# A change to a kernel

A Trainium2 kernel in raw Bass. Each change is traced through the code before it is run; then its result is given, and at the end why.

## The inputs

From the reference program:

~~~python
D_MODEL = 1024
BATCH = 1
SEQ = 256
DEPTH = 2
HEAD_DIM = 64
N_FOX = 6
N_DSA = 5
N_SB = 5
N_IDX_HEADS = 8
IDX_DIM = 64
TOPK_MAX = 256
N_MEM = 256
N_CA_HEADS = 4
CA_HEAD_DIM = 128
D_FF = 2816
ROPE_THETA = 10000.0
Q_BLOCK = 128
NORM_EPS = 1e-6
N_BRANCH = 3
HALF_STEP = 0.5
FGATE_BIAS_OFFSET = 3.0
FOX_W = N_FOX * HEAD_DIM
DSA_W = N_DSA * HEAD_DIM
SB_W = N_SB * HEAD_DIM
CA_W = N_CA_HEADS * CA_HEAD_DIM
IN_SPLITS = (3 * FOX_W, N_FOX, 3 * DSA_W, N_IDX_HEADS * IDX_DIM, IDX_DIM, N_IDX_HEADS, 3 * SB_W, N_BRANCH * D_MODEL)
D_IN = 3 * FOX_W + N_FOX + 3 * DSA_W + N_IDX_HEADS * IDX_DIM + IDX_DIM + N_IDX_HEADS + 3 * SB_W + N_BRANCH * D_MODEL
MIX_WIDTH = D_MODEL
SSD_HEADS = 8
SSD_HEAD_DIM = 64
SSD_INNER = SSD_HEADS * SSD_HEAD_DIM
SSD_GROUPS = 2
SSD_STATE = 128
SSD_CONV = 4
SSD_CHUNK = 256
SSD_XBC = SSD_INNER + 2 * SSD_GROUPS * SSD_STATE
SC_HEADS = 4
SC_HEAD_DIM = 64
SC_WIDTH = SC_HEADS * SC_HEAD_DIM
SC_CONV = 3
NSA_HEADS = 4
NSA_HEAD_DIM = 64
def setup_inputs(seed=0):
    out = dict(first_inputs(seed))
    for name, value in second_inputs(seed + 1).items():
        if name != "x":
            out[name + "_2"] = value
    return out
def setup_inputs(seed=0):
    import zlib
    import numpy as np
    out = dict(_drawn_inputs(seed))
    spreads = {}
    factors = {'ca_norm': 6.855,
     'mem_norm': 6.093,
     'ssd_d_2': 5.052,
     'ssd_norm_w_2': 3.205,
     'cmp_k_pos_2': 64.0,
     'cmp_v_pos_2': 28.475,
     'ffn_norm_w_2': 3.147,
     'ffn_conv_b_2': 3.199,
     'final_norm_w_2': 8.691,
     'ffn2_norm': 3.374}
    for name, (base, spread) in spreads.items():
        noise = np.random.default_rng([zlib.crc32(name.encode()), seed]).standard_normal(out[name].shape)
        drawn = base * np.exp(spread * noise) if base else spread * noise
        out[name] = jnp.asarray(drawn.astype(out[name].dtype))
    for name, factor in factors.items():
        out[name] = (out[name] * factor).astype(out[name].dtype)
    return out
~~~

## The kernel

This version passes the check below. Parts that the changes do not touch are left out, as marked.

~~~python
import numpy as np
import concourse.bass as bass
from concourse import mybir
import itertools
from contextlib import ExitStack
F32 = mybir.dt.float32
I32 = mybir.dt.int32
ALU = mybir.AluOpType
ACT = mybir.ActivationFunctionType
AX = mybir.AxisListType
P = 128
D = 1024
S = 256
T = S // P
C = D // P
# ... lines 16 to 95 left out
    def value(self, name):
        return self.n.get(name, 0)
class Banks:
    def __init__(self, n, where):
        self.n, self.where, self.queue = n, where, [(b, None) for b in range(4)]
# ... lines 101 to 105 left out
    def first(self, these):
        self.count(len(self.queue))
        self.queue.sort(key=lambda entry: these.index(entry[0]) if entry[0] in these else len(these))
# ... lines 109 to 112 left out
        b, _ = self.queue.pop(0)
# ... lines 114 to 124 left out
        self.queue = [(b, r) for b, r in self.queue if b < 4]
        return sorted(last.items())
    def set_free(self, queue):
        self.count(len(self.queue))
        self.queue = queue
    def all_free(self):
        self.count(len(self.queue))
        self.queue = [(b, None) for b, _ in self.queue]
    def released(self, name="dve_released"):
        return self.n.value(name) + sum(r == name for _, r in self.queue)
def build(nc, io, out, plan, found):
    const_at, _ = constants()
    n_const = sum(w for _, w in const_at.values())
    ctx = ExitStack()
    with ctx:
# ... lines 140 to 144 left out
        xg = sb("xg", [P, C, S])
        hT = sb("hT", [P, C, S])
        memN = sb("memN", [P, C, S])
        rbc = sb("rbc", [P, S])
# ... lines 149 to 152 left out
        arena = sb("arena", [P, 11100])
# ... lines 154 to 162 left out
        a4 = sb("a4", [P, 4, S])
        b4 = sb("b4", [P, 4, S])
# ... lines 165 to 167 left out
        bank = [ctx.enter_context(nc.psum_tensor(f"bank{i}", [P, 512], F32)) for i in range(8)]
# ... lines 169 to 174 left out
        class Carve:
            def __init__(self, t, at=0):
                self.t, self.at = t, at
            def __call__(self, *dims):
                w = int(np.prod(dims))
                v = self.t[:, self.at:self.at + w]
                self.at += w
                assert self.at <= self.t.shape[1]
                if len(dims) == 2:
                    return v.rearrange("p (a b) -> p a b", b=dims[1])
                if len(dims) == 3:
                    return v.rearrange("p (a b c) -> p a b c", b=dims[1], c=dims[2])
                return v
# ... lines 188 to 202 left out
        ca = Carve(arena)
# ... lines 204 to 212 left out
        ca = Carve(arena)
        cqT, ckT, cv, coT = ca(CA_H, S), ca(CA_H, S), ca(T, CA_W), ca(CA_H, S)
        value_parts = [ca(3, P) for _ in range(2)]
        ca = Carve(arena)
# ... lines 217 to 231 left out
        ca = Carve(arena)
        sums = [ca(4, 512) for _ in range(3)]
        out_rows = ca(T, D)
        ups, up_parts = ca(4, S), ca(2, S)
        ca = Carve(arena, 3 * 4 * 512)
        mem_rows, mem_sq = ca(T, D), ca(T, D)
        ang = mem_sq.rearrange("p t (f s) -> p t f s", s=S)[:, :, 0:2, :]
        trn = mem_sq.rearrange("p t (f s) -> p t f s", s=S)[:, :, 2:4, :]
        posf = ca(S)
        gate_places = {name: v_.rearrange("p (k two) s -> p k (two s)", two=2)
                       for name, v_ in (("xg", xg[:, :, :]), ("gates", gates[:, 16:24, :]), ("scores", ixs))}
        exp_warm = sb("exp_warm", [P, 1])
        gate_aside = [a4[:, :, :].rearrange("p a b -> p (a b)")[:, 3 * P * k:3 * P * (k + 1)] for k in range(2)]
# ... lines 245 to 250 stand in the diff
        head_places = [cg(4, 512) for _ in range(2)]
        head_kept = [e4[:, 0:2, :], a4[:, 2:4, :]]
        head_aside = e4[:, 2:4, :].rearrange("p a b -> p (a b)")
        cw = Carve(work, T * CA_H * S)
        memory_t = [cw(4, P) for _ in range(4)]
        cg = Carve(g3)
        mem_sums = [cg(4, 512) for _ in range(3)]
        Th = work[:, 22 * S:22 * S + 2048].rearrange("p (i c s) -> p i c s", i=4, s=P)
        snaps = [t_[:, :, :].rearrange("p a b -> p (a b)").rearrange("p (i s) -> p i s", s=P) for t_ in (dmask, topw)]
        cs_ = Carve(small)
        ms, rstd, nhalf = cs_(2), cs_(2), cs_(2)
# ... lines 262 to 273 left out
        sem = {name: ctx.enter_context(nc.semaphore(name)) for name in (
            [f"weights_in{r}" for r in range(RING)]
            + ["ident_in", "x_in0", "x_in1", "consts_in",
# ... lines 277 to 290 left out
               "xg_ready",
# ... lines 292 to 297 left out
               "gate_tapped", "up_raw", "up_tapped", "conv_done", "silu_done", "up_convolved", "up_summed",
               "sums_made", "pair_read", "pair_staged", "product_done", "snapped", "t_ready", "tg_ready", "turn_done", "turn_kept",
               "halves_turned", "turned_used", "keys_turned", "keys_doubled", "kv_doubled",
# ... lines 301 to 307 stand in the diff
               "gate_ready",
               "mem_squared", "mem_rstd_done", "mem_scaled", "mem_ready", "memg_ready", "memt_ready", "weighed",
# ... lines 310 to 316 left out
        where = {}
# ... lines 318 to 357 left out
        SETS = ((4, 3, 2), (5, 6, 7))
        FIRST_SET = (0, 3, 2)
        def ffn_banks(f, early):
            return [bank[k][:, 0:P] for k in (FIRST_SET if f == early == 0 else SETS[f % 2])]
# ... lines 362 to 370 stand in the diff
            return gains[:, 16 * i + 8 * l + c:16 * i + 8 * l + c + 1]
        def gain2(l, at, c=0):
# ... lines 373 to 383 left out
        def tok_parts(cols):
            parts, a = [], 0
            for o, w, _ in cols:
                parts.append((a, o, w))
# ... lines 388 to 394 left out
            return w[:, 0:js, 0, 0, :], w[:, 0:js, 1, 0, :], w[:, 0:js, 0, 1, :], w[:, 0:js, 1, 1, :]
        def sums_of(i, n_, js, place=sums):
# ... lines 397 to 403 stand in the diff
        class Loader:
            def __init__(self, sp, n):
                self.sp, self.n, self.g, self.used = sp, n, 0, [None] * RING
            def slot(self, used_by):
                last = self.used.pop(0)
                self.used.append(used_by)
# ... lines 410 to 419 left out
            def down(self, w, l, rows, order=None):
                slots = -(-rows // (2 * P))
                tail = slots - tail_of(slots)
                for k in range(slots):
                    r = self.slot(("down_used", 1) if k < tail else ("acc_done", 4 if k == tail else 0))
                    v = ring[r][:, :].rearrange("p (c n) -> p c n", n=D)
                    first = P * order[2 * k] if order else 2 * P * k
# ... lines 427 to 434 left out
            def first(self, w_gu, between):
                r = self.slot(("up_done", 2))
                v = ring[r][:, :].rearrange("p (c n) -> p c n", n=S)
                for half, done in enumerate(("first_in", f"weights_in{r}")):
                    for a, o in ((0, 0), (P, D_FF)):
                        self.sp.dma_start(v[:, 4 * half:4 * half + 4, a:a + P],
                                          w_gu[0, 512 * half:512 * half + 512, o:o + P]
                                          .rearrange("(c p) n -> p c n", p=P)).then_inc(sem[done], 16)
                    if half == 0:
                        between()
# ... lines 445 to 458 left out
            def down_s(self, w_down, l, passes, short=False):
                for half in range(2):
                    for js in passes:
# ... lines 462 to 465 left out
                        first = 2 * P * js[0]
# ... lines 467 to 578 left out
        def _(pe):
# ... lines 580 to 582 left out
            def free(kind, releaser="dve_released"):
                last = banks.oldest()
                if last:
                    pe.wait_ge(sem[last[0]], last[1])
                return bank[banks.take(kind, releaser)]
# ... lines 588 to 594 left out
                        pe.wait_ge(sem["xg_ready"], n("xg_ready"))
# ... lines 596 to 711 left out
                    pe.wait_ge(sem["head_sums"], n("head_sums"))
# ... lines 713 to 717 left out
                            pe.wait_ge(sem["head_turned"], ahead)
                        if a is s2:
                            pe.wait_ge(sem["head_sums"], n("head_sums"))
                        for c in range(4):
                            mm = pe.matmul(out_, a[:, c, :], b_[:, c, :], start=(c == 0), stop=(c == 3))
                    mm.then_inc(sem["head_done"], 1)
                pe.wait_ge(sem["t_ready"], n("t_ready"))
# ... lines 725 to 734 left out
                    pe.wait_ge(sem["sums_made"], 2 * i + 2)
# ... lines 736 to 738 left out
                        pe.wait_ge(sem["dve_released"], first_read)
# ... lines 740 to 763 left out
                pe.wait_ge(sem["sums_made"], 2 * i + 2)
# ... lines 765 to 871 left out
                    pe.wait_ge(sem["xg_ready"], n("xg_ready"))
# ... lines 873 to 877 left out
                    pe.wait_ge(sem["xg_ready"], n("xg_ready"))
# ... lines 879 to 881 left out
                            mm.then_inc(sem["up_done"], 1)
                norm_step(1)
            sums_in = [sums]
            def ffn_s(between=None, early=EARLY_S, sums_free=False):
# ... lines 886 to 901 left out
                            .then_inc(sem["up_done"], 1)
# ... lines 903 to 905 left out
                    pe.wait_ge(sem["t_ready"], n("t_ready"))
                b11, b12, b21, b22 = src[:, 0:4, 0:P], src[:, 0:4, P:S], src[:, 4:8, 0:P], src[:, 4:8, P:S]
                t1, t2, t3, t4 = (Th[:, k, :, :] for k in range(4))
                for f in range(early, N_F):
                    slots.next(2)
                    a11, a12, a21, a22 = blocks_up(slots.r)
                    i = len(sum_slots)
                    s1, s2, s3, s4 = sums_of(i, P, 4, sums_in[0])
                    ra, rb, rc = ffn_banks(f, early)
                    def ahead(k):
                        if k in (1, 2):
                            pe.wait_ge(sem["sums_made"], 2 * i + k)
                        if f == 1 and k == 1:
                            norm_step(1.5 if two_norms[0] else 1)
                            factors_in[0] = 5
                    if f > early:
                        pe.wait_ge(sem["gu_ready"], gu0 + f - 1)
                    snap0 = n.value("snapped")
                    if f == early == 0:
                        pe.wait_ge(sem["sums_made"], 2 * i + 2)
# ... lines 926 to 942 left out
            def first_products(blocks, weight_sums, halves, token_sums, tiles, snap0):
                a11, a12, a22 = blocks
# ... lines 945 to 947 left out
                ra, rb, rc = tiles
# ... lines 949 to 955 left out
                        mm.then_inc(sem["product_done"], 1)
                lo, hi, all_ = (0, 1), (2, 3), (0, 1, 2, 3)
                factors_in[0] = 1
                if low_first:
                    pe.wait_ge(sem["xg_ready"], x0 + 1)
                    part(ra, a11, b11, lo, True, False)
                    pe.wait_ge(sem["xg_ready"], x0 + 2)
                    part(ra, a11, b11, hi, False, True)
                    pe.wait_ge(sem["xg_ready"], x0 + 3)
                    part(rc, s4, b22, lo, True, False)
                    part(rb, a12, b21, lo, True, False)
                    pe.wait_ge(sem["xg_ready"], x0 + 4)
                    part(rc, s4, b22, hi, False, True)
                else:
                    pe.wait_ge(sem["xg_ready"], x0 + 2)
# ... lines 971 to 973 left out
                    pe.wait_ge(sem["xg_ready"], x0 + 4)
# ... lines 975 to 978 left out
                pe.wait_ge(sem["t_ready"], t0 + 1)
                pe.wait_ge(sem["snapped"], snap0 + 1)
                part(ra, s2, t2, all_, False, True)
                pe.wait_ge(sem["snapped"], snap0 + 2)
                part(rc, s1, t1, all_, False, True)
                pe.wait_ge(sem["t_ready"], t0 + 2)
                pe.wait_ge(sem["snapped"], snap0 + 3)
# ... lines 986 to 988 left out
                pe.wait_ge(sem["t_ready"], t0 + 3)
                pe.wait_ge(sem["snapped"], snap0 + 4)
                part(ra, a22, t4, all_, False, True)
            def products(seven, snap0, bank_read=None):
                for i, (a, b_, out_, snap, start) in enumerate(seven):
                    if bank_read:
                        bank_read(i)
                    if snap:
                        pe.wait_ge(sem["snapped"], snap0 + snap)
                    for c in range(4):
                        mm = pe.matmul(out_, a[:, c, :], b_[:, c, :], start=(start and c == 0), stop=(c == 3),
                                       skip_group_check=True)
# ... lines 1001 to 1006 stand in the diff
                        first_slot = (slots.r, slots.loaded)
                    view, loaded = slots.next(2)
# ... lines 1009 to 1018 stand in the diff
                    else:
                        slots.next(2)
# ... lines 1021 to 1038 stand in the diff
                    pe.wait_ge(sem["gate_ready"], gate0 + len(ORDER2) - tiles)
                    pe.wait_ge(sem["snapped"], snap0 + 5 * (last_ - tiles))
                down_s(PASS, lambda: read(1), lambda: read(0), lambda: pe.wait_ge(sem["gu_ready"], gu0 + len(ORDER2)),
                       short=True)
                banks.all_free()
                n("gate_ready", len(ORDER2))
                n("snapped", 5 * last_)
                n("gu_ready", len(ORDER2))
                chunk_order[0] = (4, 5, 0, 1, 6, 7, 2, 3)
            def down_s(passes, first_banks, second_banks=None, all_gu=None, short=False):
                tg0, pairs_ = n.value("tg_ready"), passes[-1][-1] + 1
                for half in range(2):
# ... lines 1051 to 1054 left out
                    for js in passes:
                        slots.next(4 if short and js == passes[-1] else 2)
                        a11, a12, a21, a22 = blocks_down(slots.r, len(js))
                        i = len(sum_slots)
                        s1, s2, s3, s4 = sums_of(i, S, len(js), sums_in[0])
                        pe.wait_ge(sem["sums_made"], 2 * i + 2)
# ... lines 1061 to 1063 left out
                        def product(name, where_, part, k):
                            j = js[k]
                            moving = dict(P1=guT[:, 2 * j, 0:P], P2=guT[:, 2 * j + 1, 0:P], P3=guT[:, 2 * j + 1, P:S],
                                          P4=Tg[:, j, 3, :], P5=Tg[:, j, 0, :], P6=Tg[:, j, 1, :], P7=Tg[:, j, 2, :])[name]
                            for m in range(2):
                                mm = pe.matmul(bank[4 * half + where_][:, S * part + P * m:S * part + P * (m + 1)],
                                               stat[name][:, k, P * m:P * (m + 1)], moving,
                                               start=(j == 0 and part == 0 and m == 0), stop=(j == pairs_ - 1),
                                               skip_group_check=True)
                            return mm
# ... lines 1074 to 1213 left out
                        pe.wait_ge(sem["dve_released"], outputs_kept)
# ... lines 1215 to 1232 left out
                    pe.wait_ge(sem["sums_made"], 2 * i + 2)
# ... lines 1234 to 1236 left out
                        pe.wait_ge(sem["dve_released"], branches_read)
# ... lines 1238 to 1246 left out
                            pe.wait_ge(sem["t_ready"], all_merged - 1 if snap == 1 else all_merged)
                        if snap:
                            pe.wait_ge(sem["snapped"], snap0 + snap)
# ... lines 1250 to 1253 left out
                            mm.then_inc(sem["product_done"], 1)
# ... lines 1255 to 1272 left out
                    def ahead(k):
                        if q == 0 and k == 4:
                            norm_step(0)
                        if q == 0 and k == 5:
                            pe.wait_ge(sem["pair_read"], read0)
                        if q == 1 and k == 0:
                            norm_step(1)
                        if q == 2 and k == 0:
                            pe.wait_ge(sem["t_ready"], n("t_ready"))
                        if q == 2 and k == 5:
                            pe.wait_ge(sem["pair_read"], read0 + 2)
                    pe.wait_ge(sem["sums_made"], 2 * i + 2)
# ... lines 1285 to 1311 left out
                    pe.wait_ge(sem["sums_made"], 2 * i + 2)
# ... lines 1313 to 1336 left out
                down(coT, CA_H, lambda k: (sem["dve_released"], weighed + k + 1))
# ... lines 1338 to 1393 left out
                pe.wait_ge(sem["dve_released"], banks.released())
# ... lines 1395 to 1434 left out
                pe.wait_ge(sem["dve_released"], keys_kept)
# ... lines 1436 to 1551 left out
            pe.wait_ge(sem["xg_ready"], n.value("xg_ready"))
# ... lines 1553 to 1560 left out
            pe.wait_ge(sem["xg_ready"], n.value("xg_ready"))
# ... lines 1562 to 1565 left out
        def _(act):
# ... lines 1567 to 1574 left out
                        act.activation(xg[:, 7, :], xT[:, 7, :], ACT.Copy, scale=gained(7)).then_inc(sem["xg_ready"], 1)
# ... lines 1576 to 1587 left out
                        act.wait_ge(sem["product_done"], p0 + product)
                        act.activation(snaps[q % 2][:, k, :], src_, ACT.Copy).then_inc(sem["snapped"], 1)
# ... lines 1590 to 1617 left out
                act.wait_ge(sem["head_done"], n("head_done"))
# ... lines 1619 to 1622 left out
                    act.wait_ge(sem["head_added"], k0 + k)
                act.activation(head_aside[:, 0:3 * P], y_[:, 0:3 * P], ACT.Copy).then_inc(sem["act_released"], 1)
                act.drain().then_inc(sem["head_copied"], 1)
# ... lines 1626 to 1683 left out
                        act.wait_ge(sem["product_done"], p0 + product)
                        act.activation(snaps[q % 2][:, k, :], src_, ACT.Copy, scale=SCALE1.get(names[j], 1.0))\
                           .then_inc(sem["snapped"], 1)
# ... lines 1687 to 1693 left out
                act.wait_ge(sem["product_done"], n("product_done", 7) - 4)
# ... lines 1695 to 1736 left out
            def ffn_s(between=None, early=EARLY_S):
                def silu(f):
                    act.wait_ge(sem["gate_ready"], n("gate_ready"))
                    act.activation(e4[:, f % 4, :], a4[:, f % 4, :], ACT.Silu).then_inc(sem["gate_sigmoid"], 1)
# ... lines 1741 to 1746 left out
                for f in range(early, N_F):
                    ra, _, rc = ffn_banks(f, early)
                    keep = snaps[f % 2]
                    p0 = n.value("product_done")
                    for k, (product, src) in enumerate(((1, ra), (2, rc), (3, ra), (5, ra))):
                        if f and k == (3 if early or f == 1 else 2):
                            silu(f - 1)
                        act.wait_ge(sem["product_done"], p0 + product)
                        act.activation(keep[:, k, :], src, ACT.Copy).then_inc(sem["snapped"], 1)
# ... lines 1756 to 1759 left out
            def ffn2_s(l):
# ... lines 1761 to 1764 left out
                def gate_tap(p):
                    act.wait_ge(sem["gate_ready"], n("gate_ready"))
                    first_tap(e4[:, p % 4, :], a4[:, p % 4, :], p, 0).then_inc(sem["gate_tapped"], 1)
                def up_part(p, tap):
# ... lines 1769 to 1772 left out
                    if tap == 1:
                        act.wait_ge(sem["up_convolved"], n.value("up_convolved"))
                        n("up_convolved")
                    act.activation(up_parts[:, tap, :], b4[:, p % 4, :], ACT.Copy, scale=vecs2[:, l, c:c + 1])                       .then_inc(sem["up_tapped"], 1)
                def silu(p):
                    w = min(P, D_FF2 - ORDER2[p] * P)
                    act.wait_ge(sem["conv_done"], n("conv_done"))
                    act.activation(a4[P - w:P, p % 4, :], e4[0:w, p % 4, :], ACT.Silu).then_inc(sem["silu_done"], 1)
                for p in range(EARLY2 - 1):
                    gate_tap(p)
                    act.wait_ge(sem["up_raw"], n("up_raw"))
                    for tap in (2, 1, 0):
                        up_part(p, tap)
# ... lines 1786 to 1795 stand in the diff
                        if p < len(ORDER2):
                            act.wait_ge(sem["product_done"], p0 + product)
                            act.activation(keep[:, k, :], src, ACT.Copy).then_inc(sem["snapped"], 1)
# ... lines 1799 to 1807 stand in the diff
                    if q:
# ... lines 1809 to 1815 stand in the diff
                        act.drain()
                        n("product_done", 7)
# ... lines 1818 to 1931 left out
                        act.wait_ge(sem["product_done"], p0 + product)
                        act.activation(snaps[q % 2][:, k, :], src_, ACT.Copy).then_inc(sem["snapped"], 1)
# ... lines 1934 to 1937 left out
                    act.wait_ge(sem["product_done"], n("product_done", 7) - 4)
# ... lines 1939 to 1994 left out
        def _(pool):
            n = Counts()
            def power(dst, src, w, done="rstd_done"):
                pool.wait_ge(sem["ms_done"], n("ms_done"))
                pool.tensor_tensor(dst, src, nhalf[:, 0:1].to_broadcast([P, w]), ALU.pow).then_inc(sem[done], 1)
# ... lines 2000 to 2022 left out
            def memory_sums():
                t1, t2, t3, t4 = memory_t
                b11, b12, b21, b22 = memG[:, 0:4, 0:P], memG[:, 0:4, P:S], memG[:, 4:8, 0:P], memG[:, 4:8, P:S]
# ... lines 2026 to 2033 left out
            def gate_turned():
                pool.wait_ge(sem["pairs_kept"], n("pairs_kept"))
                b11, b12, b21, b22 = hT[:, 0:4, 0:P], hT[:, 0:4, P:S], hT[:, 4:8, 0:P], hT[:, 4:8, P:S]
# ... lines 2037 to 2043 left out
            def sums_at(place, r, loaded):
                pool.wait_ge(sem[loaded[0]], loaded[1])
                a11, a12, a21, a22 = blocks_up(r)
# ... lines 2047 to 2064 left out
                sums_at("xg", *fox_slots[l]).then_inc(sem["fox_sums"], 1)
# ... lines 2066 to 2077 left out
            def head_turned(l):
                b11, b12, b21, b22 = xg[:, 0:4, 0:P], xg[:, 0:4, P:S], xg[:, 4:8, 0:P], xg[:, 4:8, P:S]
                t1, t2, t3, t4 = head_t
                pool.wait_ge(sem["xg_ready"], gained_at[l])
                pool.tensor_tensor(t1, b12, b11, ALU.subtract)
                pool.tensor_tensor(t3, b22, b12, ALU.subtract)
                pool.drain().then_inc(sem["head_turned"], 1)
# ... lines 2085 to 2087 left out
                pool.tensor_tensor(t4, b21, t2, ALU.subtract).then_inc(sem["head_turned"], 1)
            def head_adds(k):
                pool.wait_ge(sem["head_copied"], n("head_copied"))
                added(head_kept[k], head_aside)
                pool.drain().then_inc(sem["head_added"], 1)
# ... lines 2093 to 2121 left out
            def gates_spread():
                for f in range(N_F):
                    g = e4[:, f % 4, :]
                    pool.wait_ge(sem["gate_sigmoid"], n("gate_sigmoid"))
                    pool.tensor_tensor(g, g, rbc[:, :], ALU.mult).then_inc(sem["gate_spread"], 1)
# ... lines 2127 to 2132 left out
            for l in range(DEPTH):
# ... lines 2134 to 2158 left out
                for _ in range(2):
                    power(rstd[:, :], ms[:, :], 2)
                gates_spread()
            power(rstd[:, :], ms[:, :], 2)
# ... lines 2163 to 2168 stand in the diff
                    pool.tensor_tensor(d[:, 1:S], d[:, 1:S], up_parts[:, 1, 0:S - 1], ALU.add)
                    pool.drain()
                    pool.wait_ge(sem["up_tapped"], n("up_tapped"))
                    pool.tensor_tensor(d[:, 2:S], d[:, 2:S], up_parts[:, 0, 0:S - 2], ALU.add)                        .then_inc(sem["up_convolved"], 1)
                pool.memset(guT[0:HD, N_F - 1, :], 0.0)
                for p in range(EARLY2 - 1):
                    taps(p)
                due = [(max(ORDER2.index(2 * j), ORDER2.index(2 * j + 1)), j) for j in range(N_J)]
                for p in range(EARLY2, len(ORDER2)):
# ... lines 2178 to 2185 stand in the diff
                        turned_sum(j)
                    pool.drain()
# ... lines 2188 to 2191 left out
                n("gu_ready", len(ORDER2))
                n("snapped", 5 * (len(ORDER2) - EARLY2))
            def pair_turned():
                pool.wait_ge(sem["h_ready"], n("h_ready", 2))
                b11, b12, b21, b22 = hT[:, 0:4, 0:P], hT[:, 0:4, P:S], hT[:, 4:8, 0:P], hT[:, 4:8, P:S]
# ... lines 2197 to 2203 left out
            def pair_sums(l, k):
# ... lines 2205 to 2214 left out
                a11, a12, a21, a22 = blocks_up(r)
# ... lines 2216 to 2234 left out
            for l in range(DEPTH):
                if l:
                    power(rstd[:, :], ms[:, :], 2)
# ... lines 2238 to 2242 left out
                pair_sums(l, 2)
                pair_sums(l, 3)
# ... lines 2245 to 2251 stand in the diff
        def _(v):
            n = Counts()
# ... lines 2254 to 2257 left out
            def tt(out_, a, b, op):
                return v.tensor_tensor(out_, a, b, op)
# ... lines 2260 to 2270 left out
            def turn_x(step, cs):
                b11, b12, b21, b22 = xg[:, 0:4, 0:P], xg[:, 0:4, P:S], xg[:, 4:8, 0:P], xg[:, 4:8, P:S]
# ... lines 2273 to 2285 left out
            def boundary(kind, gained, scale=1.0, turn=False):
                for k in range(4):
# ... lines 2288 to 2290 left out
                    if kind == "turned":
                        ts(xg[:, 2 * k, :], b[:, 0, :], gained(2 * k), None, ALU.mult)
                        ts(xg[:, 2 * k + 1, :], b[:, 1, :], gained(2 * k + 1), None, ALU.mult)\
                            .then_inc(sem["xg_ready"], 1)
# ... lines 2295 to 2304 left out
                        .then_inc(sem["xg_ready"], 1)
# ... lines 2306 to 2311 left out
                                ins.then_inc(sem["t_ready"], 1)
# ... lines 2313 to 2403 left out
            def make_sums(between=None):
                i = made[0]
                made[0] += 1
                loaded, _, (r, js, place) = sum_slots[i]
                if i >= 3:
                    v.wait_ge(sem[sum_slots[i - 3][1][0]], sum_slots[i - 3][1][1])
                v.wait_ge(sem[loaded[0]], loaded[1])
                a11, a12, a21, a22 = blocks_up(r) if js is None else blocks_down(r, js)
                s1, s2, s3, s4 = sums_of(i, P, 4, place) if js is None else sums_of(i, S, js, place)
                tt(s1, a21, a22, ALU.add)
                tt(s3, a11, a21, ALU.subtract).then_inc(sem["sums_made"], 1)
                if between:
                    between()
                v.drain()
# ... lines 2418 to 2426 stand in the diff
                tt(t1, b12, b11, ALU.subtract)
                tt(t3, b22, b12, ALU.subtract)
                v.drain()
                tt(t2, b22, t1, ALU.subtract)
                v.drain()
                tt(t4, b21, t2, ALU.subtract).then_inc(sem["t_ready"], 1)
            def last_gains():
                v.tensor_copy(gains[:, 16:96], bank[4][:, S + 16:S + 96])
            def ffn_s(between=None, early_=EARLY_S, sums_free=False):
                def early_read(f):
                    j = f % 4
                    v.wait_ge(sem["up_done"], n("up_done"))
                    tt(a4[:, j, :], seen("dve", "up_done")[:, 0:S], rbc[:, :], ALU.mult)\
                        .then_inc(sem["dve_released"], 1)
                    v.drain().then_inc(sem["gate_ready"], 1)
                    v.wait_ge(sem["up_done"], n("up_done"))
                    tt(b4[:, j, :], seen("dve", "up_done")[:, 0:S], rbc[:, :], ALU.mult)\
                        .then_inc(sem["dve_released"], 1)
                def early(f):
# ... lines 2446 to 2448 left out
                    tt(guT[:, f, :], e4[:, j, :], b4[:, j, :], ALU.mult).then_inc(sem["gu_ready"], 1)
# ... lines 2450 to 2464 left out
                for f in range(early_, N_F):
                    j = f % 4
                    ra, rb, rc = ffn_banks(f, early_)
                    keep = snaps[f % 2]
                    p0, k0 = n.value("product_done"), n.value("snapped")
                    v.wait_ge(sem["snapped"], k0 + 3)
                    v.wait_ge(sem["product_done"], p0 + 4)
                    tt(a4[:, j, P:S], keep[:, 2, :], rc, ALU.add)
                    v.wait_ge(sem["product_done"], p0 + 6)
# ... lines 2474 to 2480 left out
                    ins.then_inc(sem["gate_ready"], 1)
                    def up_part():
                        v.wait_ge(sem["snapped"], k0 + 4)
# ... lines 2484 to 2495 left out
                        v.wait_ge(sem["product_done"], p0 + 7)
# ... lines 2497 to 2506 left out
            def boundary_s(kind, gained, scale, rope=False, last_products=None, turn=False):
# ... lines 2508 to 2517 left out
                def half(p):
                    def product(where_, part):
                        return bank[4 * p + where_][:, S * part:S * (part + 1)].rearrange("p (m s) -> p m s", s=P)
# ... lines 2521 to 2550 left out
                            .then_inc(sem["xg_ready"], 1)
# ... lines 2552 to 2573 left out
                if turn:
                    v.drain()
                    v.wait_ge(sem["xg_ready"], n.value("xg_ready"))
                    for step in (1, 2, 3, 4):
                        ins = turn_x(step, slice(2, 4))
                        if ins:
                            ins.then_inc(sem["t_ready"], 1)
# ... lines 2581 to 2586 left out
                tt(hT[:, 0, :], hT[:, 0, :], hT[:, 1, :], ALU.add).then_inc(sem["sums_ready"], 1)
            def col(l, c):
                return vecs2[:, l, c:c + 1]
            def ffn2_s(l):
                def raw(p):
                    v.wait_ge(sem["up_done"], n("up_done"))
                    tt(a4[:, p % 4, :], seen("dve", "up_done")[:, 0:S], rbc[:, :], ALU.mult)\
                        .then_inc(sem["dve_released"], 1)
                    v.drain().then_inc(sem["gate_ready"], 1)
                    if ORDER2[p] < 21:
                        v.wait_ge(sem["up_done"], n("up_done"))
                        tt(b4[:, p % 4, :], seen("dve", "up_done")[:, 0:S], rbc[:, :], ALU.mult)\
                            .then_inc(sem["dve_released"], 1)
                        v.drain().then_inc(sem["up_raw"], 1)
                def conv(p):
                    d, src, c = e4[:, p % 4, :], a4[:, p % 4, :], 66 + ORDER2[p]
                    v.wait_ge(sem["gate_tapped"], n("gate_tapped"))
                    stt(d[:, 1:S], src[:, 0:S - 1], col(l, c + 44), d[:, 1:S], ALU.mult, ALU.add)
                    v.drain()
                    stt(d[:, 2:S], src[:, 0:S - 2], col(l, c), d[:, 2:S], ALU.mult, ALU.add).then_inc(sem["conv_done"], 1)
                def product(p):
                    f = ORDER2[p]
                    w = min(P, D_FF2 - f * P)
                    v.wait_ge(sem["silu_done"], n("silu_done"))
                    if w == P:
                        v.wait_ge(sem["up_convolved"], n("up_convolved"))
                        up_ = ups[:, p % 4, :]
                    else:
                        up_ = e4[P - w:P, p % 4, :]
# ... lines 2616 to 2640 stand in the diff
                        make_sums()
                        product(p - 2)
                    conv(p)
                    n("product_done", 7)
                    n("snapped", 5)
                def last_products():
                    for p in (2, 1):
                        product(len(ORDER2) - p)
                return last_products
            roped_tiles = [0]
            def rotated(b, w, blk, xr_, dst, in_bank=True):
# ... lines 2652 to 2654 left out
                    ins.then_inc(sem["dve_released"], 1)
                tt(a4[0:w, 1, :], xr_[0:w, buf, :], rope[0:w, blk, 1, :], ALU.mult).then_inc(sem["turned_used"], 1)
# ... lines 2657 to 2661 left out
            def proj1(l):
                def head_sums(k):
                    r, loaded = head_slots[len(HEADS1) * l + k]
                    a11, a12, a21, a22 = blocks_up(r)
# ... lines 2666 to 2668 left out
                    tt(s3, a11, a21, ALU.subtract).then_inc(sem["head_sums"], 1)
# ... lines 2670 to 2673 left out
                    tt(s4, a12, s2, ALU.subtract).then_inc(sem["head_sums"], 1)
                    yield
                def head_normed(k):
                    v.wait_ge(sem["head_added"], len(HEADS1) * l + k + 1)
# ... lines 2678 to 2680 left out
                first = head_sums(0)
# ... lines 2682 to 2688 left out
                b11, b12, b21, b22 = hT[:, 0:4, 0:P], hT[:, 0:4, P:S], hT[:, 4:8, 0:P], hT[:, 4:8, P:S]
# ... lines 2690 to 2694 left out
                tt(t4, b21, t2, ALU.subtract).then_inc(sem["t_ready"], 1)
# ... lines 2696 to 2699 left out
                        ALU.mult, ALU.mult).then_inc(sem["dve_released"], 1)
# ... lines 2701 to 2711 left out
                for q, tiles in enumerate(PAIRS1):
                    ra, rb, rc = (bank[k][:, 0:P] for k in SETS[q % 2])
                    keep = snaps[q % 2]
# ... lines 2715 to 2721 left out
                    ahead = q >= len(PAIRS1) - 2
# ... lines 2723 to 2725 left out
                    v.wait_ge(sem["snapped"], k0 + 3)
                    v.wait_ge(sem["product_done"], p0 + 4)
# ... lines 2728 to 2731 left out
                    v.wait_ge(sem["product_done"], p0 + 6)
# ... lines 2733 to 2735 left out
                    v.wait_ge(sem["snapped"], k0 + 4)
                    tt(d1[:, P:S], keep[:, 3, :], keep[:, 1, :], ALU.add)
                    v.wait_ge(sem["product_done"], p0 + 7)
# ... lines 2739 to 2752 left out
                v.wait_ge(sem["product_done"], n("product_done", 7))
# ... lines 2754 to 3044 left out
                def conv(i, src):
                    d = xbc[:, i, :]
                    ts(d, src, taps(40 + i), taps(48 + i), ALU.mult, ALU.add)
                    for back in (1, 2, 3):
                        v.drain()
                        ins = stt(d[:, back:S], src[:, 0:S - back], taps(40 + i - 8 * back), d[:, back:S],
                                  ALU.mult, ALU.add)
                    return ins
# ... lines 3053 to 3328 left out
~~~

## The check

Each version is built for the chip and then run in the instruction-level simulator with its race detector on. The run must end, and the outputs must be finite and agree with the reference within bounds. A version can fail by a data race, a semaphore race, a deadlock, NaN or inf, wrong values, a read of memory that it has not written, or a refusal by the build. The simulator fills memory that was never written with NaN and refuses most reads of bytes that still belong to an earlier tile.

## Change 1, to the kernel above

~~~diff
--- before.py
+++ after.py
@@ -245,6 +245,8 @@
         pair_places = [v_[:, :, :].rearrange("p (k two) s -> p k (two s)", two=2) for v_ in (xg, memN, xg, memN)]
         pair_kept = [zE[:, 0:2, :], scm[:, 4:6, :], zE[:, 0:2, :], zE[:, 2:4, :]]
         pair_aside = [pair_aside[k] for k in (1, 0, 1, 2)]
+        ca = Carve(arena, 3 * 4 * 512)
+        gained_t = [ca(4, P) for _ in range(4)]
         merged_t = [t_[:, a:a + 2, :].rearrange("p a (b s) -> p (a b) s", s=P) for t_ in (b4, e4) for a in (0, 2)]
         cg = Carve(g3)
         head_t = [cg(4, P) for _ in range(4)]
@@ -301,7 +303,7 @@
                "rstd2_done", "value_kept", "value_added", "tokens_kept", "first_sums", "first_paired", "first_kept", "first_added", "fox_sums", "fox_paired", "fox_kept", "fox_added",
                "h_ready",
                "gate_sigmoid", "gate_spread",
-               "head_turned", "head_sums", "head_done", "head_copied", "head_added",
+               "gained_turned", "head_turned", "head_sums", "head_done", "head_copied", "head_added",
                "pair_turned", "gained_used", "pair_sums", "pair_done", "pair_copied", "pair_added", "z_ready", "hidden_made",
                "pairs_kept", "scores_kept", "gate_turned", "gate_sums", "gate_paired", "gate_kept", "gate_kept_v", "gate_added",
                "gates_ready",
@@ -362,9 +364,9 @@
         MEM_SETS = ((6, 3, 7), (0, 2, 1), (4, 2, 5), (6, 3, 7))
         PASS = ((0,), (1, 2), (3, 4), (5, 6), (7, 8), (9, 10))
         LAST_ROWS = D_FF2 - P
-        ORDER2 = (0, 1, 21) + tuple(range(2, 21))
-        EARLY2 = 3
-        LOADS2 = (0, 1, 3, 2) + tuple(range(4, 22))
+        ORDER2 = (0, 21) + tuple(range(1, 21))
+        EARLY2 = 2
+        LOADS2 = (0, 2, 1) + tuple(range(3, 22))
         DOWN_P = (("P1", 0, 0), ("P6", 0, 1), ("P7", 1, 0), ("P4", 1, 1), ("P5", 2, 0), ("P3", 2, 1), ("P2", 3, 0))
         def gain(name, l, c=0):
             i = ("ffn1", "mix", "ca", "mem", "ffn2").index(name)
@@ -397,7 +399,7 @@
             return [place[i % 3][:, k, 0:js * n_].rearrange("p (j n) -> p j n", n=n_) for k in range(4)]
         def staged(q, j):
             return b4[:, 2 * j + q % 2, :]
-        sum_slots, gate_slots, pair_slots, first_slots, fox_slots, head_slots, gained_at = [], [], [], [], [], [], []
+        sum_slots, gate_slots, pair_slots, first_slots, fox_slots, head_slots, gained_at, gained_at2 = [], [], [], [], [], [], [], []
         def tail_of(slots):
             return min(2, slots)
         block = ctx.enter_context(nc.Block())
@@ -1001,6 +1003,7 @@
                     mm.then_inc(sem["product_done"], 1)
             def ffn2_s():
                 gu0, gate0, snap0 = n.value("gu_ready"), n.value("gate_ready"), n.value("snapped")
+                banks.first((0, 1))
                 for p, f in enumerate(ORDER2[:EARLY2]):
                     if p == EARLY2 - 1:
                         slots.next(2)
@@ -1009,10 +1012,15 @@
                     view = view.rearrange("p (c n) -> p c n", n=S)
                     pe.wait_ge(*loaded)
                     for half in range(2 if f < 21 else 1):
-                        b = free("up_done")
+                        if f < 21:
+                            b = free("up_done")
+                        else:
+                            b = bank[7]
+                            where["up_done"].append(7)
+                            banks.queue.append((7, "dve_released"))
                         up(b, view, half * P, P, xg, first=(p == 0 and half == 0)).then_inc(sem["up_done"], 1)
                         norm_step(2 * p + half)
-                pe.wait_ge(sem["t_ready"], n("t_ready"))
+                gained_at2.append(n.value("xg_ready"))
                 for q in range(len(ORDER2) - EARLY2):
                     if q == 0:
                         slots.r, slots.loaded = first_slot
@@ -1021,18 +1029,28 @@
                     a11, a12, a21, a22 = blocks_up(slots.r)
                     i = len(sum_slots)
                     s1, s2, s3, s4 = sums_of(i, P, 4, sums_in[0])
-                    ra, rb, rc = (bank[k][:, 0:P] for k in SETS[1 - q % 2])
-                    b11, b12, b21, b22 = hT[:, 0:4, 0:P], hT[:, 0:4, P:S], hT[:, 4:8, 0:P], hT[:, 4:8, P:S]
-                    t1, t2, t3, t4 = (Th[:, k, :, :] for k in range(4))
-                    pe.wait_ge(sem["sums_made"], 2 * i + 2)
+                    ra, rb, rc = (bank[k][:, 0:P] for k in SETS[q % 2])
+                    src = hT if q else xg
+                    b11, b12, b21, b22 = src[:, 0:4, 0:P], src[:, 0:4, P:S], src[:, 4:8, 0:P], src[:, 4:8, P:S]
+                    t1, t2, t3, t4 = (Th[:, k, :, :] for k in range(4)) if q else gained_t
+                    def ahead(k):
+                        if k in (1, 2):
+                            pe.wait_ge(sem["sums_made"], 2 * i + k)
+                        if q == 0 and k == 1:
+                            pe.wait_ge(sem["gained_turned"], n("gained_turned"))
+                    pe.wait_ge(sem[slots.loaded[0]], slots.loaded[1])
+                    if q == 0:
+                        pe.wait_ge(sem["gate_ready"], gate0 + 1)
                     if q == 1:
+                        pe.wait_ge(sem["t_ready"], n("t_ready"))
                         pe.wait_ge(sem["dve_released"], banks.released())
+                        banks.set_free([(b, None) for b in (2, 3, 0, 1)])
                     if q >= 2:
                         pe.wait_ge(sem["gate_ready"], gate0 + EARLY2 + q - 1)
                         pe.wait_ge(sem["snapped"], snap0 + 5 * (q - 1))
                     products(((a11, b11, ra, 0, True), (s1, t1, rc, 0, True), (s2, t2, ra, 1, False),
                               (s4, b22, rc, 2, False), (s3, t3, ra, 3, False), (a12, b21, rb, 0, True),
-                              (a22, t4, ra, 4, False)), snap0 + 5 * q)
+                              (a22, t4, ra, 4, False)), snap0 + 5 * q, ahead)
                     sum_slots.append((slots.loaded, ("product_done", n("product_done", 7)), (slots.r, None, sums_in[0])))
                 last_ = len(ORDER2) - EARLY2
                 def read(tiles):
@@ -1786,10 +1804,9 @@
                 for _ in range(2 * EARLY2 - 1):
                     n("up_done")
                     seen("act", "up_done")
-                silu(0)
                 for p in range(EARLY2, len(ORDER2) + 1):
                     q = p - EARLY2
-                    ra, _, rc = (bank[k][:, 0:P] for k in SETS[1 - q % 2])
+                    ra, _, rc = (bank[k][:, 0:P] for k in SETS[q % 2])
                     keep = snaps[p % 2]
                     p0 = n.value("product_done")
                     def snap(k, product, src):
@@ -1799,9 +1816,7 @@
                     snap(0, 1, ra)
                     gate_tap(p - 1)
                     snap(1, 2, rc)
-                    if q == 0:
-                        silu(p - 2)
-                    else:
+                    if q:
                         act.wait_ge(sem["up_summed"], n("up_summed"))
                         up_part(p - 1, 2)
                     snap(2, 3, ra)
@@ -1809,7 +1824,11 @@
                         up_part(p - 1, 1)
                         up_part(p - 1, 0)
                     snap(3, 5, ra)
-                    silu(p - 1)
+                    if q == 1:
+                        silu(0)
+                        silu(1)
+                    if q:
+                        silu(p - 1)
                     if p < len(ORDER2):
                         act.wait_ge(sem["product_done"], p0 + 7)
                         act.activation(b4[:, p % 4, 0:P], ra, ACT.Copy).then_inc(sem["snapped"], 1)
@@ -2163,6 +2182,16 @@
             power(ms2[:, :], ms[:, :], 2)
             def ffn2_s(l):
                 gu0, snap0 = n.value("gu_ready"), n.value("snapped")
+                b11, b12, b21, b22 = xg[:, 0:4, 0:P], xg[:, 0:4, P:S], xg[:, 4:8, 0:P], xg[:, 4:8, P:S]
+                t1, t2, t3, t4 = gained_t
+                pool.wait_ge(sem["xg_ready"], gained_at2[l])
+                pool.tensor_tensor(t1, b12, b11, ALU.subtract)
+                pool.tensor_tensor(t3, b22, b12, ALU.subtract)
+                pool.drain()
+                power(rstd[:, :], ms[:, :], 2)
+                pool.tensor_tensor(t2, b22, t1, ALU.subtract)
+                pool.drain()
+                pool.tensor_tensor(t4, b21, t2, ALU.subtract).then_inc(sem["gained_turned"], 1)
                 def taps(p):
                     d = ups[:, p % 4, :]
                     pool.wait_ge(sem["up_tapped"], n("up_tapped"))
@@ -2178,8 +2207,12 @@
                     q = p - EARLY2
                     pool.wait_ge(sem["snapped"], snap0 + 5 * q + 4)
                     keep = snaps[p % 2]
-                    pool.tensor_tensor(b4[:, p % 4, P:S], keep[:, 3, :], keep[:, 1, :], ALU.add)\
-                        .then_inc(sem["up_summed"], 1)
+                    ins = pool.tensor_tensor(b4[:, p % 4, P:S], keep[:, 3, :], keep[:, 1, :], ALU.add)
+                    if q == 0:
+                        pool.drain()
+                        pool.wait_ge(sem["snapped"], snap0 + 5)
+                        ins = pool.tensor_tensor(b4[:, p % 4, :], b4[:, p % 4, :], rbc[:, :], ALU.mult)
+                    ins.then_inc(sem["up_summed"], 1)
                     if due[0][0] <= p - 3:
                         at, j = due.pop(0)
                         pool.wait_ge(sem["gu_ready"], gu0 + at + 1)
@@ -2245,7 +2278,6 @@
                 pair_adds(2)
                 pair_adds(3)
                 power(rstd[:, :], ms[:, :], 2)
-                power(rstd[:, :], ms[:, :], 2)
                 ffn2_s(l)
             power(rstd[:, :], ms[:, :], 2)
         @block.vector
@@ -2418,9 +2450,11 @@
                 tt(s2, s1, a11, ALU.subtract)
                 v.drain()
                 tt(s4, a12, s2, ALU.subtract).then_inc(sem["sums_made"], 1)
-            def turn_h(ts_=[Th[:, k, :, :] for k in range(4)]):
+            def turn_h(ts_=[Th[:, k, :, :] for k in range(4)], between=None):
                 for k in range(2):
                     tt(hT[:, 4 * k:4 * k + 4, :], xg[:, 4 * k:4 * k + 4, :], spread(4), ALU.mult)
+                if between:
+                    between()
                 v.drain()
                 b11, b12, b21, b22 = hT[:, 0:4, 0:P], hT[:, 0:4, P:S], hT[:, 4:8, 0:P], hT[:, 4:8, P:S]
                 t1, t2, t3, t4 = ts_
@@ -2616,25 +2650,29 @@
                     tt(guT[P - w:P, f, :], a4[P - w:P, p % 4, :], up_, ALU.mult).then_inc(sem["gu_ready"], 1)
                 row_factors(make_sums)
                 raw(0)
-                turn_h()
-                raw(1)
+                turn_h(between=lambda: raw(1))
+                make_sums()
                 conv(0)
-                raw(2)
-                conv(1)
-                make_sums()
-                product(0)
-                conv(2)
                 for p in range(EARLY2, len(ORDER2)):
                     j, q = p % 4, p - EARLY2
-                    _, rb, rc = (bank[k][:, 0:P] for k in SETS[1 - q % 2])
+                    _, rb, rc = (bank[k][:, 0:P] for k in SETS[q % 2])
                     keep = snaps[p % 2]
                     p0, k0 = n.value("product_done"), n.value("snapped")
                     v.wait_ge(sem["snapped"], k0 + 3)
                     v.wait_ge(sem["product_done"], p0 + 4)
                     tt(a4[:, j, P:S], keep[:, 2, :], rc, ALU.add)
                     v.wait_ge(sem["product_done"], p0 + 6)
-                    tt(a4[:, j, 0:P], keep[:, 0, :], rb, ALU.add).then_inc(sem["gate_ready"], 1)
-                    if p < len(ORDER2) - 1:
+                    ins = tt(a4[:, j, 0:P], keep[:, 0, :], rb, ALU.add)
+                    if q == 0:
+                        v.drain()
+                        ins = tt(a4[:, j, :], a4[:, j, :], rbc[:, :], ALU.mult)
+                    ins.then_inc(sem["gate_ready"], 1)
+                    if q == 0:
+                        make_sums()
+                        conv(1)
+                    elif p < len(ORDER2) - 1:
+                        if q == 1:
+                            product(0)
                         product(p - 2)
                         make_sums()
                     else:
~~~

### Trace

1. The hunks in order.
- `gained_t`: four [128,4,128] views of the arena from word 6144. A new semaphore `gained_turned`.
- `ORDER2` becomes (0, 21, 1..20), `EARLY2` 2, `LOADS2` (0, 2, 1, 3..21). A new list `gained_at2`.
- PE: banks 0 and 1 are taken first, tile 21 goes to bank 7, the first seven-product tile reads `xg` and `gained_t`, the sets start at `SETS[0]`, and the waits change.
- ACT: the sets start at `SETS[0]`, `silu` calls move.
- Pool: it makes `gained_t`, runs one `power` inside `ffn2_s`, and scales `b4` at q=0.
- DVE: `turn_h` takes `between`, the order of `raw`/`conv`/`make_sums` changes, and `a4` is scaled at q=0.

2. Space. Each view is 512 words, so `gained_t` covers 6144..8192. `sums` ends at 6144 and `ups` starts at 8192. `out_rows` and `mem_rows` share the range. Are they live? By their names they hold output and memory rows, and their uses are in left-out lines. The printed cross-attention carves end at 4864. No printed line reads the range during this stage.

3. Weight order. PE takes slots: position 0, then at p=1 (`EARLY2 - 1`) one slot kept as `first_slot` for position 2, then position 1. `LOADS2` gives 0, 2, 1, which agrees. From q=1 on, `slots.next` gives 3, 4, ... 21. The loader's release counts are left out.

4. Early banks. `banks.first((0, 1))` makes the two halves of f=0 take banks 0 and 1. Tile 21 skips `free` and writes bank 7. Does anything still read bank 7? Its likely last reader is the preceding boundary. The `xg` chunks come from that boundary, and the first `up` consumes all of them. `norm_step(0)` and `norm_step(1)` also precede tile 21, but their bodies are left out. If `norm_step` itself used bank 7, DVE could read it during the write. The passing `ffn_s` issues `norm_step(1)` at f=1, k=1, right at the product into rc = bank 7, and starts with `FIRST_SET`, which replaces bank 4. That points at bank 4 as one of the norm's banks, so 7 appears free, on indirect evidence.

5. Bank 7's bookkeeping. `where["up_done"]` gets 0, 1, 7. DVE's `raw(0)` reads two and `raw(1)` one, since 21 is not below 21. ACT skips `2 * EARLY2 - 1` = 3. The queue gains three `dve_released` entries, and DVE increments three times. At q=1, `banks.released()` therefore waits for all three before bank 7 is used by set (5, 6, 7). The 7 then leaves through `set_free`.

6. Banks 4, 3, 2 at q=0. PE waits `gate0 + 1`. That increment is the drain after `raw(0)`'s gate half, behind `row_factors` on DVE, so DVE's read of the norm result into `rbc` is over. Older DVE reads of 2 and 3 are over too. An ACT read of them would belong to the preceding mixer, whose results feed the boundary. Closed by the gate wait.

7. Do later bank waits still fit? At q, PE waits `gate0 + 2 + q - 1`, that is q+1 increments. Tile q-2 supplies number 2 + (q-2) + 1 = q+1. At q=2 that is 3, tile 0; at q=10, 11, tile 8; at q=19, 20, tile 17. Snapped `5 * (q - 1)` covers tile q-2 as well. The last tile, q=19, uses `SETS[1]` = (5,6,7). Before, q=18 used `SETS[1 - 0]`, the same set, so `read(1)` before banks 0..3 and `read(0)` before 4..7 keep their meaning.

8. Sums. PE now consumes 20 up tiles. DVE makes one in `row_factors`, one after `turn_h`, then one for each p=2..20, which is 19: 21 in all, 20 plus the first down pass. Before it was 1+1+18 = 20 for 19 tiles plus one. At k=1 PE waits `2i+1`, which covers s1 and s3; at k=2 it waits `2i+2`, after s2's drain and s4. Products k=3 and 4 follow.

9. `gained_t`. Pool waits `xg_ready` at `gained_at2[l]`, computes t1 and t3, drains, runs `power`, then t2, drain, t4 with the increment. PE waits at k=1, before t1. Could Pool's new wait stop the norm? `xg_ready` comes from the boundary, which needs no factor of this norm, provided the moved `power` is this norm's. One removed and one added keeps the count at two before `taps`. The first fits the norm inside the preceding mixer. No cycle appears: PE's early `up`s of f=0 need nothing that comes after Pool's new wait.

10. Arithmetic. The q=0 tile multiplies ungained-by-rstd `xg`; the combinations are linear, and scaling each token column afterwards by `rbc` equals scaling before. DVE scales all of `a4[:, 2, :]` after both halves and a drain. Pool writes `b4[:, 2, P:S]`, drains, waits snapped +5 for ACT's `0:P` write, and scales the whole. GpSimd touches only SBUF here. `rbc` precedes `gate0 + 1`, hence the snaps.

11. First trips on ACT and DVE. ACT p=2: snap 0, `gate_tap(1)`, snaps 1, 2, 3, then the fifth; no wait on Pool. DVE p=2: gate, sums, `conv(1)`, `conv(2)`. `conv(2)` needs `gate_tap(2)`, which ACT issues at p=3 after product 1 of q=1. Can PE reach it while DVE sits in `conv(2)`? q=1 needs t_ready and three releases, all issued before the DVE loop. Yes.

12. ACT p=3: `up_summed` from Pool p=2 (snapped +5 only), up parts, snap 3, then `silu(0)`, `silu(1)`, `silu(2)`, with conv 0..2 already issued. Its up_parts tap 1 waits the earlier convolution, `taps(0)` on Pool. DVE p=3 finishes its gate tile, then `product(0)` and `product(1)`; p=4 does `product(2)`, p=20 does 18, p=21 does 19, and `last_products` does 20 and 21. One each.

13. Slot reuse. `a4[:, 0, :]` is rewritten by DVE at p=4 after `product(0)` at p=3. `e4[:, 0, :]` and `ups` slot 0 are rewritten by ACT at p=5 behind the gate of tile 4. `snaps[0]` at q=2 follows `up_summed` and the gate of tile 0. Ordered.

14. Pool's `due`. Positions are j=0 at 2, j=1 at 4, ..., j=9 at 20, j=10 at 21, ascending. The first pop at p=5 waits for `product(2)`, issued by DVE at p=4. The wait `gu0 + at + 1` matches in-order products. `taps` calls in the loop are left out; 1 + 20 up tiles agree with their convolutions.

15. Counts: `gate_ready` 2+20 = 22, `snapped` 100, `t_ready` waited once at q=1, `gained_turned` once per layer. `turn_h` still drains after `raw(1)` before reading `hT`. All agree.

16. No fault was found. The riskiest new access is tile 21's write into bank 7 without `free`; the all-chunk `xg_ready` consumption before it and the `banks.released()` wait after it close it, with `norm_step`'s bank unseen. The free order left by `set_free` is a smaller risk. The forecast is a pass.

Verdict before the run: it passes the check (chance of passing: 76 in 100).

### Result

The version passed the check. It also gave the right result on a Trainium2 chip.

## Why change 1 passed

A near version failed with a data race:

~~~text
PsumBankConflict: PSUM bank conflict (core 0): PE WRITE(bank2) and the earlier DVE READ(bank2) both use PSUM bank 2, partitions 0-31, and nothing orders them: the earlier instruction is DVE instruction #2639 and engine PE is only synchronized with DVE instructions through #2636.
Prior Instruction I-22009 : DVE TensorTensor wait:S[product_done]>=1068 out=[dt.float32@a4_set+384:[[1024, 128], [1, 128]]] in=[dt.float32@topw_set+256:[[512, 128], [1, 128]], dt.float32@bank2_set:[[512, 128], [1, 128]]] op=AluOpType.add 
[cut]
~~~

From that version to this one (the hunks that bear on the fault; 3 others are left out):

~~~diff
--- before.py
+++ after.py
@@ -1024,5 +1030,5 @@
                     i = len(sum_slots)
                     s1, s2, s3, s4 = sums_of(i, P, 4, sums_in[0])
-                    ra, rb, rc = (bank[k][:, 0:P] for k in SETS[1 - q % 2])
+                    ra, rb, rc = (bank[k][:, 0:P] for k in SETS[q % 2])
                     src = hT if q else xg
                     b11, b12, b21, b22 = src[:, 0:4, 0:P], src[:, 0:4, P:S], src[:, 4:8, 0:P], src[:, 4:8, P:S]
@@ -1800,5 +1807,5 @@
                 for p in range(EARLY2, len(ORDER2) + 1):
                     q = p - EARLY2
-                    ra, _, rc = (bank[k][:, 0:P] for k in SETS[1 - q % 2])
+                    ra, _, rc = (bank[k][:, 0:P] for k in SETS[q % 2])
                     keep = snaps[p % 2]
                     p0 = n.value("product_done")
@@ -2649,5 +2656,5 @@
                 for p in range(EARLY2, len(ORDER2)):
                     j, q = p % 4, p - EARLY2
-                    _, rb, rc = (bank[k][:, 0:P] for k in SETS[1 - q % 2])
+                    _, rb, rc = (bank[k][:, 0:P] for k in SETS[q % 2])
                     keep = snaps[p % 2]
                     p0, k0 = n.value("product_done"), n.value("snapped")
~~~

The rule comes from the PSUM page and the message: PE and DVE may not touch one bank and quadrant unordered. The easiest place to break is the handover from the last gate/up tile to `down_s`. Its first half writes `bank[4 * half + where_]`, banks 0 to 3, after only `read(1)`, which leaves the last tile's reads open. The last tile must therefore sit in (5, 6, 7).

`EARLY2` 2 leaves 20 tiles, last q = 19. The near version kept `SETS[1 - q % 2]`, which at 19 gives (4, 3, 2). Its message shows DVE writing `a4_set+384`, which is slot 1, columns P:S, from `topw_set+256`, which is `keep[:, 2, :]` of the odd snapshot, and from bank 2. That fits p = 21 and `tt(a4[:, j, P:S], keep[:, 2, :], rc, ALU.add)`. The PE writer is not named; likely it is P5 or P3 of the first down pass, with PE ordered only through DVE #2636 while the read is #2639.

This version uses `SETS[q % 2]` on PE, ACT and DVE, so q = 19 lands in (5, 6, 7) and q = 18 in (4, 3, 2), which `read(1)` covers. The old kernel had 19 tiles, last q = 18, where `SETS[1 - q % 2]` also gave (5, 6, 7).

The trace in hindsight. The forecast was right. Step 7 decided it: last q = 19 in `SETS[1]`, so `read(1)` and `read(0)` keep their meaning. The recount gives 20 tiles, 22 `gate_ready` and 100 `snapped`, as written. Step 8 miscounts the sums: the `else` branch at p = 21 also calls `make_sums()` before `product(p - 2)`, so this stage makes 22, for 20 tiles and the first two down passes. The old kernel made 21, for 19 tiles and two down passes. The error does not change the forecast, because the surplus is two down passes in both versions. Step 16 ranked bank 7 as the riskiest access and did not rank the set parity, though step 7 had closed it. Steps 2, 4, 9 and 14 rested partly on left-out lines: the arena's other users, `norm_step`'s bank, which norm each `power` serves, and the loop's `taps`. The pass settles those doubts for the simulator; the correct chip result was reported separately.

To carry over. When a change alters how many tiles alternate between two PSUM bank sets, recompute which set the last tile uses and compare it with the banks the next stage writes before that tile's reads are awaited.
